# A change to a kernel

A Trainium2 kernel in raw Bass. Each change is traced through the code before it is run; then its result is given, and at the end why.

## The inputs

From the reference program:

~~~python
D_MODEL = 1024
BATCH = 1
SEQ = 256
DEPTH = 2
GRID_W = 64
CTX_LEN = 256
N_EVEN = (DEPTH + 1) // 2
N_ODD = DEPTH // 2
EPS = 1e-6
CONV_CH = D_MODEL // 2
CONV_W = 3
NA_HEADS = 8
NA_HEAD_DIM = D_MODEL // 2 // NA_HEADS
NA_DIM = NA_HEADS * NA_HEAD_DIM
WIN_H = 8
WIN_W = 16
EVEN_IN = 3 * CONV_CH + 3 * NA_DIM
EVEN_OUT = CONV_CH + NA_DIM
RET_HEADS = 4
RET_QK_DIM = D_MODEL // RET_HEADS
RET_V_DIM = 2 * RET_QK_DIM
RET_CHUNK = 128
RET_QK = RET_HEADS * RET_QK_DIM
RET_V = RET_HEADS * RET_V_DIM
ODD_IN = 2 * RET_QK + 2 * RET_V
ROPE_BASE = 10000.0
N_GROUPS = 4
EXPERTS_PER_GROUP = 8
EXPERT_HIDDEN = D_MODEL // 4
TOP_K_IN_GROUP = 2
GROUP_HIDDEN = EXPERTS_PER_GROUP * EXPERT_HIDDEN
kernel_name = 'hybrid_dit_shortconv_natten_retnet_hmoe'
_drawn_inputs = setup_inputs
def setup_inputs(seed: int = 0) -> dict:
    key = jax.random.key(seed)
    ks = jax.random.split(key, 24)
    f32 = jnp.float32
    D = D_MODEL
    def nrm(k, shape, s):
        return jax.random.normal(k, shape, f32) * s
    decay_base = -(5.0 + jnp.arange(RET_HEADS, dtype=f32)) * math.log(2.0)
    return {
        'x': nrm(ks[0], (BATCH, SEQ, D), 1.0),
        'c': nrm(ks[1], (BATCH, D), 1.0),
        'ctx': nrm(ks[2], (BATCH, CTX_LEN, D), 1.0),
        'c_ctx': nrm(ks[3], (D,), 1.0),
        'ada_w': nrm(ks[4], (DEPTH, D, 6 * D), 0.5 * D ** -0.5),
        'ada_b': nrm(ks[5], (DEPTH, 6 * D), 0.02),
        'norm1_g': 1.0 + nrm(ks[6], (DEPTH, D), 0.02),
        'norm2_g': 1.0 + nrm(ks[7], (DEPTH, D), 0.02),
        'w_in_e': nrm(ks[8], (N_EVEN, D, EVEN_IN), D ** -0.5),
        'conv_w': nrm(ks[9], (N_EVEN, CONV_W, CONV_CH), CONV_W ** -0.5),
        'na_rpb': nrm(ks[10], (N_EVEN, NA_HEADS, 2 * WIN_H - 1, 2 * WIN_W - 1), 0.1),
        'w_out_e': nrm(ks[11], (N_EVEN, EVEN_OUT, D), EVEN_OUT ** -0.5),
        'w_in_o': nrm(ks[12], (N_ODD, D, ODD_IN), D ** -0.5),
        'ret_decay_f': decay_base + nrm(ks[13], (N_ODD, RET_HEADS), 0.05),
        'ret_decay_b': decay_base + nrm(ks[14], (N_ODD, RET_HEADS), 0.05),
        'w_out_o': nrm(ks[15], (N_ODD, RET_V, D), RET_V ** -0.5),
        'router_gw': nrm(ks[16], (DEPTH, D, N_GROUPS), D ** -0.5),
        'router_gb': nrm(ks[17], (DEPTH, N_GROUPS), 0.01),
        'router_ew': nrm(ks[18], (DEPTH, D, N_GROUPS * EXPERTS_PER_GROUP), D ** -0.5),
        'router_eb': nrm(ks[19], (DEPTH, N_GROUPS * EXPERTS_PER_GROUP), 0.01),
        'moe_w1': nrm(ks[20], (DEPTH, N_GROUPS, D, GROUP_HIDDEN), D ** -0.5),
        'moe_w3': nrm(ks[21], (DEPTH, N_GROUPS, D, GROUP_HIDDEN), D ** -0.5),
        'moe_w2': nrm(ks[22], (DEPTH, N_GROUPS, GROUP_HIDDEN, D), EXPERT_HIDDEN ** -0.5),
        'final_g': 1.0 + nrm(ks[23], (D,), 0.02),
    }
def setup_inputs(seed=0):
    import zlib
    import numpy as np
    out = dict(_drawn_inputs(seed))
    spreads = {}
    factors = {'norm1_g': 3.565,
     'norm2_g': 3.814,
     'na_rpb': 36.029,
     'router_gb': 27.945,
     'router_eb': 18.453,
     'final_g': 8.645}
    for name, (base, spread) in spreads.items():
        noise = np.random.default_rng([zlib.crc32(name.encode()), seed]).standard_normal(out[name].shape)
        drawn = base * np.exp(spread * noise) if base else spread * noise
        out[name] = jnp.asarray(drawn.astype(out[name].dtype))
    for name, factor in factors.items():
        out[name] = (out[name] * factor).astype(out[name].dtype)
    return out
~~~

## The kernel

This version passes the check below. Parts that the changes do not touch are left out, as marked.

~~~python
from contextlib import ExitStack
import numpy as np
import concourse.bass as bass
from concourse import mybir
F32 = mybir.dt.float32
F32R = mybir.dt.float32r
U32 = mybir.dt.uint32
I32 = mybir.dt.int32
ALU = mybir.AluOpType
ACT = mybir.ActivationFunctionType
AX_X = mybir.AxisListType.X
P = 128
D = 1024
KC = D // P
SEQ = 256
# ... lines 16 to 32 left out
TILES = (4, 2)
# ... lines 34 to 37 left out
BANKS = 8
# ... lines 39 to 85 left out
def plan_jobs():
    jobs = {}
    n = 0
    def add(*name):
        nonlocal n
        jobs[name] = n
        n += 1
# ... lines 93 to 98 left out
    for t in range(4):
        for half in range(2):
            add("hT", 0, t, half)
# ... lines 102 to 128 left out
            add("ada", *AFTER_WO[i])
    def experts(layer):
        for t in range(TILES[layer]):
            for half in range(2):
# ... lines 133 to 138 stand in the diff
        nonlocal n
        jobs[("moe", layer)] = n
        n += EXPERTS * PER_EXPERT
    experts(0)
    for t in range(2):
# ... lines 144 to 154 stand in the diff
        for t in range(4):
            add("rv", h, t)
        for a in range(2):
            add("rs", h, a)
# ... lines 159 to 162 left out
        if h + 1 < R_HEADS:
            for t in range(2):
                add("rg", h + 1, t)
# ... lines 166 to 188 left out
A_XN = 6144
A_CONV = 8192
A_HIGH = 12288
A_TMP = 14336
# ... lines 193 to 198 stand in the diff
A_XN1 = (6144, 13824)
A_HIGH_ODD = (11264, 7680)
A_Y = (0, 2048, 4096, 8704)
def backbone(nc, ins, consts, out):
# ... lines 203 to 207 left out
    with stack:
# ... lines 209 to 212 left out
        mod_rows_d = nc.dram_tensor("mod_rows_d", [12, 2, D], F32).ap()
        h2_d = [nc.dram_tensor(f"h2_d{l}", [TILES[l] * P, D], F32).ap() for l in range(2)]
        table_d = [nc.dram_tensor(f"table_d{l}", [TILES[l] * P * EXPERTS, 1], U32).ap() for l in range(2)]
        y_d = [nc.dram_tensor(f"y_d{l}", [TILES[l] * P * 4, D // 2], F32).ap() for l in range(2)]
# ... lines 217 to 222 left out
        res = sb("res", [P, 4, D])
        hT, hT_parts = both_types("hT", [P, KC, 4 * P])
        bc_gate, gate_parts = both_types("bc_gate", [P, 2, D])
# ... lines 226 to 230 left out
        cvec = sb("cvec", [P, KC, 32])
# ... lines 232 to 234 left out
        modT = sb("modT", [P, 2, 2, KC, 2])
        stat = sb("stat", [P, 3, 4])
        rw = sb("rw", [P, KC, 36])
# ... lines 238 to 253 left out
        ident = const("ident")
        def A(at, *shape):
            n = 1
            for s in shape:
                n *= s
            v = arena[:, at:at + n]
            if len(shape) == 2:
                v = v.rearrange("p (a b) -> p a b", b=shape[1])
            if len(shape) == 3:
                v = v.rearrange("p (a b c) -> p a b c", b=shape[1], c=shape[2])
            return v
        banks = [stack.enter_context(nc.psum_tensor(f"bank{b}", [P, 512], F32)) for b in range(BANKS)]
        arrived_s = [sem(f"weights_in{s}") for s in range(RING)]
        full_s = [sem(f"psum_full{b}") for b in range(BANKS)]
        free_s = [sem(f"psum_free{b}") for b in range(BANKS)]
# ... lines 269 to 282 left out
        s_h2, s_h2_out = sem("h2_ready"), sem("h2_stored")
# ... lines 284 to 308 left out
        def bank(n):
            return banks[n % BANKS]
        def job(*name):
            return JOBS[name]
        def begin(eng, n, turn=0):
            if isinstance(turn, int):
                v = n // BANKS + 2 * turn
                if v > 0:
                    eng.wait_ge(free_s[n % BANKS], v)
            else:
                eng.wait_ge(free_s[n % BANKS], turn * 2 + n // BANKS)
        def done(eng, n, turn=0):
            eng.wait_ge(full_s[n % BANKS], turn * 2 + (n // BANKS + 1))
        def taken(eng, n, turn=0):
            eng.wait_ge(free_s[n % BANKS], turn * 2 + (n // BANKS + 1))
# ... lines 324 to 373 left out
        def high_rows(layer, k):
            if k < 4:
                return gate_parts[:, k:k + 2, :]
            at = A_HIGH + 512 * (k - 4) if layer == 0 else A_HIGH_ODD[k // 2 - 2]
# ... lines 378 to 384 left out
        def _(sp):
            sp.dma_start(crow[0:8, :], c.rearrange("a (k p) -> (a k) p", p=P)).then_inc(s_c, 16)
            sp.dma_start(crow[8:16, :], c_ctx.rearrange("(k p) -> k p", p=P)).then_inc(s_c, 16)
            sp.dma_start(con[:, :], shape_c).then_inc(s_con, 16)
            sp.dma_start(cwrow, conv_w[0].rearrange("w (k p) -> (w k) p", p=P)).then_inc(s_cw, 16)
            def ada_block(a):
                layer, q = ada_name(a)
                for m in range(4):
                    n = U_ADA[a] + m
                    room(sp, n)
                    sp.dma_start(unit(n).rearrange("p (k n) -> p k n", k=KC),
                                 ada_w[layer, :, q * D + 256 * m:q * D + 256 * m + 256].rearrange(
                                     "(k p) n -> p k n", p=P)).then_inc(arrived_s[n % RING], 16)
            for a in range(2):
                ada_block(a)
                if a == 0:
                    sp.dma_start(res[:, 0:2, :], x[0].rearrange("(t p) d -> p t d", p=P)).then_inc(s_x, 16)
                    sp.dma_start(res[:, 2:4, :], ctx_in[0].rearrange("(t p) d -> p t d", p=P)).then_inc(s_x, 16)
            def columns(w, n, col):
                room(sp, n)
                sp.dma_start(unit(n).rearrange("p (k n) -> p k n", k=KC),
                             w[0, :, col:col + 256].rearrange("(k p) n -> p k n", p=P)
                             ).then_inc(arrived_s[n % RING], 16)
            def rows(w, n, row):
                room(sp, n)
                sp.dma_start(unit(n).rearrange("p (k n) -> p k n", k=2),
# ... lines 411 to 420 left out
                ada_block(a)
            for m in range(4):
                rows(w_out_e, U_WOUT_E + m, 256 * m)
            for a in range(10, 12):
# ... lines 425 to 430 stand in the diff
                with sp.Fori(1, GROUPS) as g:
                    for m in range(24):
                        back = moe_reader(layer, m + 12) if m < 12 else moe_reader(layer, m - 12)
                        turn = (g - 1) * 2 if m < 12 else g * 2
                        done(sp, back, turn)
                        e, part = divmod(m, 3)
                        load_part(layer, g, e, part, u0 + m, g * 2)
            def load_part(layer, g, e, part, n, turn):
                u = unit(n)
                if part < 2:
# ... lines 441 to 443 left out
                    dst = u.rearrange("p (k n) -> p k n", k=KC)
# ... lines 445 to 448 left out
                sp.dma_start(dst, src).then_inc(arrived_s[n % RING], 16)
            def overflow(layer):
                sp.wait_ge(s_idx, layer + 1)
                count = sp.value_load(fullest[0:1, 0:1], min_val=0, max_val=4 * P)
                with sp.If(count > SLOTS):
                    done(sp, job("moe", layer) + EXPERTS * PER_EXPERT - 1)
                    with sp.Fori(0, TILES[layer] * P // SLOTS - 1) as b:
                        with sp.Fori(0, GROUPS) as g:
                            with sp.Fori(0, PER_GROUP) as e:
                                sp.wait_ge(ov[layer, "y"], b * EXPERTS + g * PER_GROUP + e + 1)
                                for w, place in ((moe_w1, 0), (moe_w3, 1)):
                                    sp.dma_start(
                                        unit(place).rearrange("p (k n) -> p k n", k=KC),
                                        w[layer, bass.ds(g, 1), :, bass.ds(e * HIDDEN, HIDDEN)].rearrange(
                                            "a (k p) n -> p (a k) n", p=P)).then_inc(ov[layer, "w"], 16)
                                sp.dma_start(
# ... lines 465 to 467 left out
                    sp.wait_ge(ov[layer, "y"], (TILES[layer] * P // SLOTS - 1) * EXPERTS + 1)
                    sp.wait_ge(ov[layer, "scat"], 16 * (TILES[layer] * P // SLOTS - 1) * EXPERTS)
            def load_results(layer):
                for u in range(EPI):
                    sp.wait_ge(s_scat[u], 16 * (TURNS * (layer + 1) + 1))
                for t in range(TILES[layer]):
                    sp.dma_start(A(A_Y[t], 2 * D),
# ... lines 475 to 488 left out
            for m in range(8):
                rows(w_out_o, U_WOUT_O + m, 256 * m)
# ... lines 491 to 493 left out
            for t in range(2):
                sp.wait_ge(s_fin, t + 1)
                sp.dma_start(out[0, t * P:(t + 1) * P, :], A(A_Y[t] + D, D)).then_inc(s_out, 16)
            sp.wait_ge(s_out, 32)
        @block.gpsimd
        def _(pool):
# ... lines 500 to 507 left out
            def load_ada_rows(a):
                layer, q = ada_name(a)
                for s in range(2):
                    pool.dma_start(ada_rows[s:P:32, a % 2, 0, :],
                                   ada_b[layer, q * D:(q + 1) * D].rearrange("(j n) -> j n", n=256)
                                   ).then_inc(s_ada_in[a % 2], 16)
                    if q in (1, 4):
                        g = (norm1_g if q == 1 else norm2_g)[layer]
                        pool.dma_start(ada_rows[s:P:32, a % 2, 1, :], g.rearrange("(j n) -> j n", n=256)
                                       ).then_inc(s_ada_in[a % 2], 16)
            def store_mod_rows(a):
                taken(pool, job("ada", *ada_name(a)))
                if a % 6 >= 2:
                    for s in range(2):
                        pool.dma_start(mod_rows_d[a, s].rearrange("(j n) -> j n", n=256),
                                       mod_rows[s:P:32, a % 2, :]).then_inc(s_stored[a % 2], 16)
            def broadcast(to, a, landed):
                pool.wait_ge(s_stored[a % 2], stored_value[a])
                src = bass.AP(mod_rows_d.tensor, a * 2 * D, [[0, P], [1, 2 * D]])
                pool.dma_start(to, src).then_inc(landed, 16)
            load_ada_rows(0)
            load_ada_rows(1)
            for i, d in enumerate((decay_f, decay_b)):
                pool.dma_start(dec[:, 4 * i:4 * i + 4], bass.AP(d.tensor, 0, [[0, P], [1, R_HEADS]])
                               ).then_inc(s_dec_in, 16)
# ... lines 533 to 547 stand in the diff
            def router_weights(layer):
                pool.dma_start(rw[:, :, 0:GROUPS], router_gw[layer].rearrange("(k p) n -> p k n", p=P)
                               ).then_inc(s_rw, 16)
                pool.dma_start(rw[:, :, GROUPS:36], router_ew[layer].rearrange("(k p) n -> p k n", p=P)
                               ).then_inc(s_rw, 16)
# ... lines 553 to 557 left out
            for layer in range(2):
                for m in range(TILES[layer]):
# ... lines 560 to 562 left out
            def scale_and_shift(layer):
                if layer == 0:
                    taken(pool, job("s", 4 * HEADS - 1))
                else:
                    done(pool, job("ryT", R_HEADS - 1, 1))
                broadcast(A(A_BCA, 2 * D), 6 * layer + 4, s_ab)
                broadcast(A(A_BCB, 2 * D), 6 * layer + 3, s_ab)
# ... lines 570 to 578 stand in the diff
                rows_out = nt * P * 4
                done(pool, job("rT", layer, nt - 1, 1))
                pool.wait_ge(s_h2_out, 64 if layer == 0 else 96)
                pool.wait_ge(s_idx, layer + 1)
                def gather(expert, u, copies):
# ... lines 584 to 586 left out
                    pool.indirect_dma_start(
                        A(A_XG + u * D, D)[0:SLOTS, :], None, h2_d[layer],
                        bass.IndirectOffsetOnAxis(gnow[:, u:u + 1], 0),
                        bounds_check=nt * P - 1, oob_is_err=False).then_inc(s_gath[u], 16)
                def scatter(expert, u, turn, copies):
                    taken(pool, n0 + PER_EXPERT * u + 3, turn)
# ... lines 593 to 603 left out
                if layer == 0:
                    store_mod_rows(11)
# ... lines 606 to 615 left out
            def overflow(layer):
                nt = TILES[layer]
# ... lines 618 to 620 left out
                with pool.If(count > SLOTS):
                    pool.wait_ge(s_addr, layer + 1)
                    pool.wait_ge(s_table_clear, 16 * TILES[1])
# ... lines 624 to 630 left out
                    with pool.Fori(0, passes) as b:
                        with pool.Fori(0, EXPERTS) as e:
                            n = b * EXPERTS + e
                            for half in range(2):
                                pool.dma_start(
                                    ov_table[half * SLOTS:(half + 1) * SLOTS, :],
# ... lines 637 to 641 left out
                            pool.indirect_dma_start(A(A_XG, D)[0:SLOTS, :], None, h2_d[layer],
# ... lines 643 to 650 left out
                                                    ).then_inc(ov[layer, "scat"], 16)
                            pool.wait_ge(ov[layer, "scat"], n * 16 + 16)
                            pool.sem_inc(s_pool_seen, 1)
            for a in range(5, 10):
# ... lines 655 to 662 stand in the diff
            pool.dma_start(A(A_ROPE, 4 * SEQ), ret_c[:, 6 * SEQ:RET_N]).then_inc(s_rope_in, 16)
            pool.wait_ge(s_comb, 4)
            pool.dma_start(A(A_RTAB, 6 * SEQ), ret_c[:, 0:6 * SEQ]).then_inc(s_ret_in, 16)
            done(pool, job("rv", R_HEADS - 1, 3))
# ... lines 667 to 674 stand in the diff
        @block.scalar
        def _(act):
            act.wait_ge(s_c, 32)
            act.activation(csil, crow, ACT.Silu).then_inc(s_csil, 1)
# ... lines 679 to 684 left out
            def mean_squares(tiles, squares, wait=None):
                for t in tiles:
                    if wait:
                        wait(t)
                    act.activation(squares or A(A_Y[t], D), res[:, t, :], ACT.Square, accum_out=stat[:, 0, t:t + 1]).then_inc(s_ms, 1)
# ... lines 690 to 695 left out
            idle_hT = hT[:, 4:6, :].rearrange("p a b -> p (a b)")
# ... lines 697 to 699 left out
            def high_weights(*js):
                for j in js:
                    n = split_unit(j)
                    arrived(act, n)
                    room(act, n + 2)
                    act.activation(parts(n + 2), unit(n), ACT.Copy).then_inc(arrived_s[(n + 2) % RING], 16)
            def turn_rows(layer, tiles):
                for t in tiles:
                    n = job("hT", layer, t, 0)
                    taken(act, job("modT", layer, 1))
                    done(act, n)
                    s = t // 2
                    for k in range(4):
                        ins = act.activation(hT[:, k, t * P:(t + 1) * P], bank(n)[:, k * P:(k + 1) * P], ACT.Identity,
                                             bias=modT[:, layer, 0, k, s:s + 1], scale=modT[:, layer, 1, k, s:s + 1])
                    ins.then_inc(free_s[n % BANKS], 1)
                    taken(act, n)
                    if layer:
                        act.wait_ge(s_comb, 4)
                    act.activation(gate_parts[:, :, t * P:(t + 1) * P], hT[:, 0:4, t * P:(t + 1) * P],
                                   ACT.Copy).then_inc(s_high_rows, 1)
# ... lines 721 to 723 left out
            for ch in range(4):
# ... lines 725 to 728 left out
                act.activation(A(A_CONV, 512), bank(n)[:, :], ACT.Copy).then_inc(free_s[n % BANKS], 1)
                high_weights(*((3,), (4, 5), (6, 7), (8, 9))[ch])
            for ch in range(4):
                n = job("q", ch)
                done(act, n)
                act.activation(A(A_Q, 4, 512)[:, ch, :], bank(n)[:, :], ACT.Copy).then_inc(free_s[n % BANKS], 1)
            high_weights(10, 11)
            for ch in range(4):
                n = job("k", ch)
                done(act, n)
                act.activation(A(A_K, 4, 512)[:, ch, :], bank(n)[:, :], ACT.Copy).then_inc(free_s[n % BANKS], 1)
            for t in range(4):
                n = job("v", t)
                done(act, n)
                act.activation(A(A_V, 4, 512)[:, t, :], bank(n)[:, :], ACT.Copy).then_inc(free_s[n % BANKS], 1)
            def turned(i):
# ... lines 745 to 748 left out
                act.activation(A(A_PT + (i // 2 % 2) * 1024, 4, SEQ)[:, 0:keys, (qt % 2) * P:(qt % 2 + 1) * P],
                               bank(n)[:, 0:keys * P].rearrange("p (k q) -> p k q", q=P), ACT.Copy
                               ).then_inc(free_s[n % BANKS], 1)
# ... lines 752 to 759 left out
            def expert_rows_turned(layer):
                nt = TILES[layer]
                base = 0 if layer == 0 else 4
                for tiles in NORM2_GROUPS[layer]:
                    mean_squares(tiles, A(A_SQUARES, D), wait=lambda t: act.wait_ge(s_mixed, base + t + 1))
                    roots(tiles[0], tiles[-1] + 1)
                for t in range(nt):
                    n = job("rT", layer, t, 0)
                    done(act, n)
                    act.activation(hT[:, 0:4, t * P:(t + 1) * P],
                                   bank(n)[:, :].rearrange("p (k q) -> p k q", q=P), ACT.Copy
                                   ).then_inc(free_s[n % BANKS], 1)
# ... lines 772 to 776 left out
            def experts(layer):
                n0 = job("moe", layer)
                with act.Fori(0, TURNS) as it:
                    for u in range(EPI):
# ... lines 781 to 783 left out
                        act.activation(A(A_XGT + b * 512, 512), bank(n)[:, :], ACT.Copy).then_inc(free_s[n % BANKS], 1)
# ... lines 785 to 788 left out
                        act.activation(A(A_HIDT + b * 128, 128), bank(n + 2)[:, 0:2 * SLOTS], ACT.Copy
                                       ).then_inc(free_s[(n + 2) % BANKS], 1)
            def overflow(layer):
# ... lines 792 to 794 left out
                with act.If(count > SLOTS):
                    for u in range(EPI):
                        act.wait_ge(s_scat[u], 16 * (TURNS * (layer + 1) + 1))
                    with act.Fori(0, (TILES[layer] * P // SLOTS - 1) * EXPERTS) as n:
# ... lines 799 to 810 left out
            def weigh_first(layer, t):
                act.wait_ge(s_y_in[t], 16 * (layer + 1))
                y = A(A_Y[t], D)
                act.activation(y, y, ACT.Copy, scale=gates[:, 0, t:t + 1]).then_inc(s_first, 1)
            def combined(base):
                return lambda t: act.wait_ge(s_comb, base + t + 1)
            high_weights(12, 13)
            for t in range(3):
                weigh_first(0, t)
            mean_squares(range(2), None, combined(0))
# ... lines 821 to 837 stand in the diff
                ins.then_inc(s_rexps, 1)
            tab = lambda k: A(A_RTAB + 512 * k, 512)
            for h in range(R_HEADS):
                for ch in range(2):
                    n = job("rk", h, ch)
                    done(act, n)
                    act.activation(A(A_RK, 2, 512)[:, ch, SEQ:512], bank(n)[:, SEQ:512], ACT.Copy).then_inc(s_ctx_keys, 1)
# ... lines 845 to 850 left out
                mark(act.activation(A(A_RD, 512), tab(1), ACT.Exp, scale=dec[:, 24 + h:25 + h]))
                mark(act.activation(A(A_EXP, 512), tab(2), ACT.Exp, scale=dec[:, 28 + h:29 + h]))
                act.wait_ge(s_factors, 2 * h + 1)
                mark(act.activation(A(A_RD + 512, 512), tab(0), ACT.Exp, scale=dec[:, 24 + h:25 + h],
                                    bias=dec[:, 32 + h:33 + h]))
                mark(act.activation(A(A_EXP, 512), tab(0), ACT.Exp, scale=dec[:, h:h + 1],
                                    bias=dec[:, 36 + h:37 + h]))
                if h + 1 < R_HEADS:
                    high_weights(*range(18 + 6 * h, 22 + 6 * h))
                for t in range(4):
                    n = job("rv", h, t)
                    done(act, n)
                    act.activation(A(A_RV, 4, 512)[:, t, :], bank(n)[:, :], ACT.Copy).then_inc(free_s[n % BANKS], 1)
# ... lines 864 to 872 left out
                if h + 1 < R_HEADS:
                    high_weights(22 + 6 * h, 23 + 6 * h)
                    silu_gate(h + 1)
                for t in range(2):
                    n = job("ryT", h, t)
                    done(act, n)
                    act.activation(A(A_RY, 16, SEQ)[:, 4 * h:4 * h + 4, t * P:(t + 1) * P],
                                   bank(n)[:, :].rearrange("p (k q) -> p k q", q=P), ACT.Copy
                                   ).then_inc(free_s[n % BANKS], 1)
# ... lines 882 to 890 left out
        def _(pe):
            def product(n, where, pairs, start=True, last=True, mark=True):
                for i, (stationary, moving) in enumerate(pairs):
                    ins = pe.matmul(where, stationary, moving, start=(start and i == 0), stop=(last and i == len(pairs) - 1))
                if mark:
                    ins.then_inc(full_s[n % BANKS], 1)
            def turn(n, to, what, size, mark):
                ins = pe.transpose(to, what, ident[0:size, 0:size])
                if mark:
                    ins.then_inc(full_s[n % BANKS], 1)
# ... lines 901 to 907 left out
            def ada(layer, q):
# ... lines 909 to 917 left out
                ins.then_inc(full_s[n % BANKS], 1)
# ... lines 919 to 930 left out
            def turn_rows(layer, tiles):
                for t in tiles:
                    pe.wait_ge(s_xn, 4 * layer + t + 1)
                    for half in range(2):
                        n = job("hT", layer, t, half)
                        begin(pe, n)
                        xn = A(norm_place(layer, t), D)
                        for k in range(4):
                            turn(n, bank(n)[:, k * P:(k + 1) * P], xn[:, (4 * half + k) * P:(4 * half + k + 1) * P], P, k == 3)
# ... lines 940 to 952 left out
            def by_weights(n, layer, j, c0, t0, w, to, mark=True):
                product(n, to, [p for k in range(KC) for p in three(w_parts(j, k, c0, P), row_parts(layer, k, t0, w))],
                        mark=mark)
# ... lines 956 to 1009 left out
            for ch in range(4):
                taken(pe, job("q", ch))
                taken(pe, job("k", ch))
                taken(pe, job("v", ch))
# ... lines 1014 to 1025 left out
            def mixed(k):
                return A(A_YC, 4, 512)[:, k, :] if k < 4 else hT[:, k - 4, :]
            def project_out(layer, i, u0, source, chunks, last=True):
                t, half = divmod(i, 2)
                n = job("wo", layer, t, half)
                if chunks[0] == 0:
                    begin(pe, n)
                for m in range(chunks[0] // 2, (chunks[-1] + 1) // 2):
                    arrived(pe, u0 + m)
                product(n, bank(n)[:, :],
                        [(source(k)[:, t * P:(t + 1) * P],
                          unit(u0 + k // 2)[:, D * (k % 2) + 512 * half:D * (k % 2) + 512 * half + 512])
                         for k in chunks], start=chunks[0] == 0, last=last, mark=last)
            for ch in range(4):
                taken(pe, job("ab", ch))
            for j in range(2 * HEADS):
                taken(pe, job("pv", j))
# ... lines 1043 to 1046 left out
            def route(layer):
                nt = TILES[layer]
                for t in range(nt):
                    pe.wait_ge(s_h2, (0 if layer == 0 else 4) + t + 1)
                    for half in range(2):
                        n = job("rT", layer, t, half)
                        begin(pe, n)
                        for k in range(4):
                            at = (4 * half + k) * P
# ... lines 1056 to 1070 stand in the diff
                member = A(A_ROUTE + 640, 5 * EXPERTS)
                w = (nt + 1) * EXPERTS
                product(n, bank(n)[:, 0:w], [(const("upper"), member[:, 0:w])], last=False, mark=False)
                for back in range(1, nt + 1):
                    product(n, bank(n)[:, EXPERTS * back:w], [(const("ones"), member[:, 0:w - EXPERTS * back])],
                            start=False, last=back == nt, mark=back == nt)
                n = job("table", layer)
                begin(pe, n)
                pe.wait_ge(s_hot, layer + 1)
                hot, valued = A(A_HOT, 8, SLOTS), A(A_VALUED, 8, EXPERTS)
                for i in range(2 * nt):
                    for half in range(2):
                        at = 4 * (i // nt) + i % nt
                        ins = pe.matmul(bank(n)[SLOTS * half:SLOTS * (half + 1), 0:EXPERTS], hot[:, at, :],
                                        valued[:, at, :], start=(i == 0), stop=(i == 2 * nt - 1))
                ins.then_inc(full_s[n % BANKS], 1)
            def experts(layer):
                n0 = job("moe", layer)
                u0 = (U_MOE0, U_MOE1)[layer]
                with pe.Fori(0, TURNS) as it:
                    for u in range(EPI):
                        n = n0 + PER_EXPERT * u
                        b = u % 2
                        begin(pe, n, it)
                        pe.wait_ge(s_gath[u], it * 16 + 16 * (TURNS * layer + 1))
                        pe.sem_inc(s_pe_seen, 1)
                        for k in range(KC):
                            turn(n, bank(n)[:, SLOTS * k:SLOTS * (k + 1)],
                                 A(A_XG + u * D, D)[0:SLOTS, k * P:(k + 1) * P], SLOTS, k == KC - 1)
                        begin(pe, n + 1, it)
                        arrived(pe, u0 + 3 * u, it)
                        arrived(pe, u0 + 3 * u + 1, it)
                        taken(pe, n, it)
                        for k in range(KC):
                            for w in range(2):
                                ins = pe.matmul(bank(n + 1)[SLOTS * w:SLOTS * (w + 1), 0:HIDDEN],
                                                A(A_XGT + b * 512 + SLOTS * k, SLOTS),
                                                unit(u0 + 3 * u + w)[:, 256 * k:256 * (k + 1)],
                                                start=(k == 0), stop=(k == KC - 1))
                        ins.then_inc(full_s[(n + 1) % BANKS], 1)
                        begin(pe, n + 2, it)
                        taken(pe, n + 1, it)
# ... lines 1113 to 1125 left out
                        ins.then_inc(full_s[(n + 3) % BANKS], 1)
            def overflow(layer):
# ... lines 1128 to 1132 left out
                with pe.If(count > SLOTS):
# ... lines 1134 to 1136 left out
                    with pe.Fori(0, total) as n:
                        pe.wait_ge(o("g"), n * 16 + 16)
                        pe.sem_inc(s_pe_seen, 1)
                        for k in range(KC):
                            ins = pe.transpose(banks[0][:, SLOTS * k:SLOTS * (k + 1)],
                                               A(A_XG, D)[0:SLOTS, k * P:(k + 1) * P], ident[0:SLOTS, 0:SLOTS])
# ... lines 1143 to 1145 left out
                        for k in range(KC):
                            for w in range(2):
                                ins = pe.matmul(banks[1][SLOTS * w:SLOTS * (w + 1), 0:HIDDEN],
                                                A(A_XGT + SLOTS * k, SLOTS), unit(w)[:, 256 * k:256 * (k + 1)],
                                                start=(k == 0), stop=(k == KC - 1))
# ... lines 1151 to 1153 left out
                        for k in range(2):
                            ins = pe.transpose(banks[2][:, SLOTS * k:SLOTS * (k + 1)],
                                               A(A_HID, 256)[0:SLOTS, k * P:(k + 1) * P], ident[0:SLOTS, 0:SLOTS])
                        ins.then_inc(o("p3"), 1)
                        pe.wait_ge(o("a3"), n + 1)
                        for k in range(2):
                            for w in range(2):
                                ins = pe.matmul(banks[3][SLOTS * w:SLOTS * (w + 1), :], A(A_HIDT + SLOTS * k, SLOTS),
                                                unit(2)[:, D * k + 512 * w:D * k + 512 * (w + 1)],
# ... lines 1163 to 1168 left out
            def ret_q(h):
                n = job("rq", h)
                begin(pe, n)
                weights_ready(12 + 6 * h)
                for ch in range(2):
                    by_weights(n, 1, 12 + 6 * h, P * ch, 0, SEQ, bank(n)[:, SEQ * ch:SEQ * (ch + 1)], mark=(ch == 1))
            def ret_g(h):
                weights_ready(15 + 6 * h)
                for t in range(2):
                    n = job("rg", h, t)
                    begin(pe, n)
                    by_rows(n, 1, 14 + 6 * h, t)
# ... lines 1181 to 1188 stand in the diff
                for ch in range(2):
                    n = job("rk", h, ch)
                    begin(pe, n)
                    weights_ready(13 + 6 * h)
                    by_weights(n, 1, 13 + 6 * h, P * ch, 0, 4 * P, bank(n)[:, :])
                weights_ready(17 + 6 * h)
                for t in range(4):
                    n = job("rv", h, t)
                    begin(pe, n)
                    by_rows(n, 1, 16 + 6 * h, t)
                taken(pe, job("rq", h))
                for ch in range(2):
                    taken(pe, job("rk", h, ch))
                pe.wait_ge(s_ctx_keys, 2 * (h + 1))
                for a in range(2):
                    n = job("rs", h, a)
                    begin(pe, n)
                    for b in range(2):
                        kt = 2 * a + b
                        product(n, bank(n)[:, SEQ * b:SEQ * (b + 1)],
                                [(A(A_RK, 2, 512)[:, ch, kt * P:(kt + 1) * P], A(A_RQ, 2, SEQ)[:, ch, :])
                                 for ch in range(2)], mark=(b == 1))
                if h + 1 < R_HEADS:
                    ret_q(h + 1)
                for t in range(4):
                    taken(pe, job("rv", h, t))
                for a in range(2):
                    taken(pe, job("rs", h, a))
                for t in range(2):
                    n = job("ro", h, t)
                    begin(pe, n)
                    product(n, bank(n)[:, :], [(A(A_RD, 4, SEQ)[:, kt, t * P:(t + 1) * P], A(A_RV, 4, 512)[:, kt, :])
# ... lines 1221 to 1223 left out
                else:
                    for hh in range(h):
                        for t in range(2):
                            taken(pe, job("ryT", hh, t))
                    project_out(1, 0, U_WOUT_O, turned_out, range(12), last=False)
                for t in range(2):
                    n = job("ryT", h, t)
                    begin(pe, n)
                    taken(pe, job("ro", h, t))
# ... lines 1233 to 1243 left out
        def _(dve):
# ... lines 1245 to 1253 left out
            dve.tensor_copy(cvec[:, :, 0:2], bank(n)[:, 0:16].rearrange("p (s k) -> p k s", s=2)).then_inc(free_s[n % BANKS], 1)
            n = job("cwT")
            done(dve, n)
            dve.tensor_copy(cwT[:, :], bank(n)[:, 0:12]).then_inc(free_s[n % BANKS], 1)
# ... lines 1258 to 1267 left out
            ts(dec[:, 32:40], dec[:, 24:32], float(SEQ), None, ALU.mult).then_inc(s_dec, 1)
# ... lines 1269 to 1271 left out
            def reciprocal_roots(a, b):
# ... lines 1273 to 1275 left out
                ts(stat[:, 0, a:b], stat[:, 0, a:b], 1.0 / D, EPS, ALU.mult, ALU.add).then_inc(s_rstd, 1)
# ... lines 1277 to 1283 left out
            def mod_block(layer, q):
                a = 6 * layer + q
                n = job("ada", layer, q)
                rows = mod_rows[:, a % 2, :]
# ... lines 1288 to 1294 left out
                if q in (1, 4):
                    step(stt(rows, bank(n)[:, 0:256], 1.0, bias, ALU.add, ALU.add))
                    tt(rows, rows, ada_rows[:, a % 2, 1, :], ALU.mult).then_inc(free_s[n % BANKS], 1)
                else:
                    tt(rows, bank(n)[:, 0:256], bias, ALU.add).then_inc(free_s[n % BANKS], 1)
            def mod_columns(layer, q):
                n = job("modT", layer, q)
                done(dve, n)
                dve.tensor_copy(modT[:, layer, q, :, :].rearrange("p (j h) s -> p h j s", h=2),
                                bank(n)[:, 0:256].rearrange("p (h j r) -> p h j r", h=2, j=4)[:, :, :, 0:2]
                                ).then_inc(free_s[n % BANKS], 1)
# ... lines 1306 to 1314 left out
            def turn_rows(layer, t):
                n = job("hT", layer, t, 1)
                s = t // 2
                if t == 0:
                    taken(dve, job("modT", layer, 1))
                done(dve, n)
                for k in range(4):
                    ins = ts(hT[:, 4 + k, t * P:(t + 1) * P], bank(n)[:, k * P:(k + 1) * P],
                             modT[:, layer, 1, 4 + k, s:s + 1], modT[:, layer, 0, 4 + k, s:s + 1], ALU.mult, ALU.add)
                ins.then_inc(free_s[n % BANKS], 1)
                taken(dve, n)
                cols = slice(t * P, (t + 1) * P)
                for k in (4, 6):
                    ins = dve.tensor_copy(high_rows(layer, k)[:, :, cols], hT[:, k:k + 2, cols])
                step(ins)
                dve.wait_ge(s_high_rows, 4 * layer + t + 1)
                for k in (4, 6, 0, 2):
                    ins = tt(hT_parts[:, k:k + 2, cols], hT[:, k:k + 2, cols], high_rows(layer, k)[:, :, cols],
                             ALU.subtract)
                ins.then_inc(s_rows, 1)
            def low_weights(*js):
                for j in js:
                    n = split_unit(j)
                    arrived(dve, n + 2)
                    tt(parts(n), unit(n), parts(n + 2), ALU.subtract).then_inc(s_low, 1)
# ... lines 1340 to 1350 left out
            for ch in range(4):
# ... lines 1352 to 1354 left out
                tt(padded[:, :, 1:SEQ + 1], A(A_CONV, 2, SEQ), bank(n)[:, :].rearrange("p (s t) -> p s t", s=2),
                   ALU.mult).then_inc(free_s[n % BANKS], 1)
# ... lines 1357 to 1362 left out
                tt(A(A_YC, 4, 512)[:, ch, :], total.rearrange("p s t -> p (s t)"), bank(n)[:, :], ALU.mult
                   ).then_inc(free_s[n % BANKS], 1)
# ... lines 1365 to 1376 left out
            def attention_scores(i):
# ... lines 1378 to 1383 left out
                if qt < 2:
# ... lines 1385 to 1387 left out
                    ts(p[:, SEQ:512], bank(n)[:, SEQ:512], scale, None, ALU.mult).then_inc(free_s[n % BANKS], 1)
                else:
                    ts(p, bank(n)[:, 0:SEQ], scale, None, ALU.mult).then_inc(free_s[n % BANKS], 1)
# ... lines 1391 to 1397 left out
            def head_out(j):
# ... lines 1399 to 1402 left out
                dve.tensor_copy(hT[b:b + HEAD_DIM, h // 2, s * SEQ:(s + 1) * SEQ], bank(n)[b:b + HEAD_DIM, 0:SEQ]
                                ).then_inc(free_s[n % BANKS], 1)
# ... lines 1405 to 1417 left out
            def add_mixer(layer, i):
                t, half = divmod(i, 2)
# ... lines 1420 to 1423 left out
                tt(tmp, bank(n)[:, :], bc_gate[:, t // 2, cols], ALU.mult).then_inc(free_s[n % BANKS], 1)
                taken(dve, n)
                ins = tt(res[:, t, cols], res[:, t, cols], tmp, ALU.add)
                if half == 0:
# ... lines 1428 to 1430 left out
            def modulated(layer, t):
                h2 = A(A_H2[layer] + t * D, D)
                step(stt(h2, res[:, t, :], stat[:, 2, t:t + 1], A(A_BCA + t // 2 * D, D), ALU.mult, ALU.mult))
                tt(h2, h2, A(A_BCB + t // 2 * D, D), ALU.add).then_inc(s_h2, 1)
            def h2_turned(layer, t):
                n = job("rT", layer, t, 1)
                done(dve, n)
                dve.tensor_copy(hT[:, 4:8, t * P:(t + 1) * P], bank(n)[:, :].rearrange("p (k q) -> p k q", q=P)
                                ).then_inc(free_s[n % BANKS], 1)
            def route(layer):
                nt = TILES[layer]
# ... lines 1442 to 1466 left out
                def wide(v, k):
                    return v.unsqueeze(2).to_broadcast([P, nt, k])
                def pick(hot, cand, values, best, idx, k):
                    step(tt(cand, values, wide(best, k), ALU.is_lt))
# ... lines 1471 to 1476 stand in the diff
                   rb[:, :].unsqueeze(1).to_broadcast([P, nt, 36]), ALU.add).then_inc(free_s[n % BANKS], 1)
                taken(dve, n)
                step(dve.tensor_reduce(m0, logit[:, :, 0:GROUPS], AX_X, ALU.max))
                tt(gap, logit[:, :, 0:GROUPS], wide(m0, GROUPS), ALU.subtract).then_inc(s_gap, 1)
# ... lines 1481 to 1523 left out
                stt(place, ranks, float(EXPERTS), const("idx_expert").unsqueeze(1).to_broadcast([P, nt, EXPERTS]),
                    ALU.mult, ALU.add).then_inc(free_s[n % BANKS], 1)
                n = job("table", layer)
                done(dve, n)
                ts(table[:, :], bank(n)[:, 0:EXPERTS], float(NO_ID), None, ALU.add).then_inc(free_s[n % BANKS], 1)
# ... lines 1529 to 1538 left out
            def experts(layer):
                n0 = job("moe", layer)
                with dve.Fori(0, TURNS) as it:
                    for u in range(EPI):
# ... lines 1543 to 1545 left out
                        tt(A(A_HID + b * 256, 256)[0:SLOTS, :], bank(n + 1)[SLOTS:P, 0:HIDDEN],
                           A(A_SL + b * 256, 256)[0:SLOTS, :], ALU.mult).then_inc(free_s[(n + 1) % BANKS], 1)
                        done(dve, n + 3, it)
                        dve.wait_ge(s_scat[u], it * 16 + 16 * (TURNS * layer + 1))
                        dve.tensor_copy(A(A_YS + u * 512, 512), bank(n + 3)[:, :]).then_inc(free_s[(n + 3) % BANKS], 1)
            def overflow(layer):
# ... lines 1552 to 1554 left out
                with dve.If(count > SLOTS):
                    with dve.Fori(0, (TILES[layer] * P // SLOTS - 1) * EXPERTS) as n:
                        dve.wait_ge(o("ix"), n * 32 + 32)
                        ts(ov_idx[0:SLOTS, 0:1], ov_table[0:SLOTS, :], 1, None, ALU.logical_shift_right)
                        ts(ov_idx[:, 1:2], ov_table[:, :], 2.0, const("half"), ALU.mult, ALU.add).then_inc(o("idx"), 1)
# ... lines 1560 to 1562 left out
            def combine(layer, t):
                dve.wait_ge(s_gate, 32 * (layer + 1))
                dve.wait_ge(s_first, 4 * layer + t + 1)
                y = A(A_Y[t], 2, D)
# ... lines 1567 to 1590 left out
            low_weights(12, 13)
            combine(0, 0)
            combine(0, 1)
            reciprocal_roots(0, 2)
            normed(1, 0)
            normed(1, 1)
            combine(0, 2)
# ... lines 1598 to 1608 stand in the diff
                ra, rb_ = A(A_RTMP, SEQ), A(A_RTMP + SEQ, SEQ)
                step(tt(ra, ps, rope(ch, 0), ALU.mult))
                step(tt(rb_[0:64, :], ps[64:128, :], rope(ch, 1)[0:64, :], ALU.mult))
                ins = tt(rb_[64:128, :], ps[0:64, :], rope(ch, 1)[64:128, :], ALU.mult)
                step(ins)
                ins = tt(to, ra, rb_, ALU.add)
                if last:
                    ins.then_inc(free_s[n % BANKS], 1)
                    taken(dve, n)
                else:
                    step(ins)
            def rotate_q(h):
                n = job("rq", h)
                done(dve, n)
# ... lines 1623 to 1631 stand in the diff
                    n = job("rk", h, ch)
                    done(dve, n)
                    dve.wait_ge(s_ctx_keys, 2 * h + ch + 1)
                    rotate(A(A_RK, 2, 512)[:, ch, 0:SEQ], bank(n)[:, 0:SEQ], ch, n, True)
                dk, e = A(A_RD, 512), A(A_EXP, 512)
# ... lines 1637 to 1644 left out
                if h + 1 < R_HEADS:
                    low_weights(*range(18 + 6 * h, 22 + 6 * h))
                for a in range(2):
# ... lines 1648 to 1650 left out
                    stt(d, bank(n)[:, :], float(R_QK) ** -0.5, d, ALU.mult, ALU.mult).then_inc(free_s[n % BANKS], 1)
                if h + 1 < R_HEADS:
                    rotate_q(h + 1)
                for t in range(2):
# ... lines 1655 to 1661 left out
                    taken(dve, job("rg", h, t))
                    stt(g, bank(n)[:, :], soft[:, 6 + t:7 + t], g, ALU.mult, ALU.mult).then_inc(free_s[n % BANKS], 1)
                if h + 1 < R_HEADS:
                    low_weights(22 + 6 * h, 23 + 6 * h)
# ... lines 1666 to 1690 left out
def kernel(**inputs):
# ... lines 1692 to 1697 left out
    def declare(name, a):
        arrays[name] = a
        return nc.dram_tensor(name, a.shape, _mybir.dt.from_np(a.dtype), kind="ExternalInput").ap()
# ... lines 1701 to 1711 left out
~~~

## The check

Each version is built for the chip and then run in the instruction-level simulator with its race detector on. The run must end, and the outputs must be finite and agree with the reference within bounds. A version can fail by a data race, a semaphore race, a deadlock, NaN or inf, wrong values, a read of memory that it has not written, or a refusal by the build. The simulator fills memory that was never written with NaN and refuses most reads of bytes that still belong to an earlier tile. The race detector takes semaphore waits and drains, with what follows from them, as order. Queue order serves between TensorE's matmuls and transposes, except in the row-tile case below; on another engine it does not order a compute instruction's write after an earlier compute instruction's read, whatever the distance. It also counts as data races, when nothing orders them, two engines on one PSUM bank and 32-partition quadrant, reads included; two matmuls from different row tiles of one tiling mode into one bank and quadrant; and two Pool instructions in which different Q7 cores both read or both write the same 16 partitions, the cores being counted from each operand's start partition. A wait on an engine's compute instruction covers its earlier compute instructions. Most reads of SBUF or PSUM bytes last written under another tensor's name are refused, padding included.

## Change 1, to the kernel above

~~~diff
--- before.py
+++ after.py
@@ -133,6 +133,7 @@
                 add("rT", layer, t, half)
             if layer == 0 and t == 1:
                 add("ada", 1, 5)
+        add("logitsT", layer)
         add("logits", layer)
         add("ranks", layer)
         add("table", layer)
@@ -144,11 +145,11 @@
         for half in range(2):
             add("hT", 1, t, half)
     add("rq", 0)
-    for t in range(2):
-        add("rg", 0, t)
     for t in range(2, 4):
         for half in range(2):
             add("hT", 1, t, half)
+    for t in range(2):
+        add("rg", 0, t)
     for h in range(R_HEADS):
         for c in range(2):
             add("rk", h, c)
@@ -193,6 +194,7 @@
 A_H2 = (4096, 10496)
 A_XG, A_XGT, A_YS, A_SL, A_HID, A_HIDT, A_ROUTE = 4096, 8192, 9216, 11264, 11776, 12288, 12544
 A_SQUARES = 13312
+A_LOGITS = 8192
 A_HOT, A_VALUED = 9216, 10240
 A_RQ, A_RK, A_RV, A_RG, A_RY, A_RD = 0, 512, 1536, 3584, 4608, 8704
 A_RTAB, A_ROPE, A_RTMP, A_RG_ODD, A_EXP = 9728, 12288, 13312, 13824, 14848
@@ -425,6 +427,11 @@
                 ada_block(a)
             def moe_stream(layer, u0):
                 for m in range(24):
+                    if m == (0, 6)[layer]:
+                        for t in range(TILES[layer]):
+                            sp.wait_ge(s_h2, 4 * layer + t + 1)
+                            sp.dma_start(h2_d[layer][t * P:(t + 1) * P, :], A(A_H2[layer] + t * D, D)
+                                         ).then_inc(s_h2_out, 16)
                     room(sp, u0 + m) if m < RING else done(sp, moe_reader(layer, m - RING))
                     e, part = divmod(m, 3)
                     load_part(layer, 0, e, part, u0 + m, 0)
@@ -533,15 +540,17 @@
             for a in range(2):
                 store_mod_rows(a)
                 load_ada_rows(a + 2)
+            for a in range(2, 4):
+                store_mod_rows(a)
+                load_ada_rows(a + 2)
             for r in range(ROWS):
                 for i in range(ROWS):
                     src = bass.AP(rpb_rev.tensor, (i - r + 7) * 31 - 48, [[1, GRID_W], [15 * 31, HEADS], [1, GRID_W]])
                     dst = A(A_BIAS + (r // 2) * 2048, HEADS, ROWS, GRID_W)[
                         GRID_W * (r % 2):GRID_W * (r % 2) + GRID_W, :, i, :]
                     pool.dma_start(dst, src).then_inc(s_bias, 16)
-            for a in range(2, 5):
-                store_mod_rows(a)
-                load_ada_rows(a + 2)
+            store_mod_rows(4)
+            load_ada_rows(6)
             gate_rows = bc_gate[:, :, :].rearrange("p s d -> p (s d)")
             done(pool, job("v", 3))
             broadcast(gate_rows, 2, s_gate)
@@ -570,9 +579,6 @@
             def second_gate(layer):
                 pool.wait_ge(s_mixed, 4 if layer == 0 else 6)
                 broadcast(gate_rows, 6 * layer + 5, s_gate)
-            def store_h2(layer, t):
-                pool.wait_ge(s_h2, (0 if layer == 0 else 4) + t + 1)
-                pool.dma_start(h2_d[layer][t * P:(t + 1) * P, :], A(A_H2[layer] + t * D, D)).then_inc(s_h2_out, 16)
             def experts(layer):
                 nt = TILES[layer]
                 n0 = job("moe", layer)
@@ -655,8 +661,6 @@
                 store_mod_rows(a)
                 load_ada_rows(a + 2)
             scale_and_shift(0)
-            for t in range(TILES[0]):
-                store_h2(0, t)
             store_mod_rows(10)
             experts(0)
             overflow(0)
@@ -667,8 +671,6 @@
             broadcast(gate_rows, 8, s_gate)
             router_weights(1)
             scale_and_shift(1)
-            store_h2(1, 0)
-            store_h2(1, 1)
             experts(1)
             overflow(1)
             pool.dma_start(A(A_SQUARES, D), bass.AP(final_g.tensor, 0, [[0, P], [1, D]])).then_inc(s_fin_g, 16)
@@ -821,17 +823,17 @@
             roots(0, 2)
             weigh_first(0, 3)
             turn_rows(1, range(2))
-            high_weights(14, 15)
             mean_squares(range(2, 4), None, combined(0))
             roots(2, 4)
-            high_weights(16, 17)
+            high_weights(14, 15)
             def silu_gate(h):
                 for t in range(2):
                     n = job("rg", h, t)
                     done(act, n)
                     act.activation(ret_gate(h)[:, t, :], bank(n)[:, :], ACT.Silu).then_inc(free_s[n % BANKS], 1)
+            turn_rows(1, range(2, 4))
+            high_weights(16, 17)
             silu_gate(0)
-            turn_rows(1, range(2, 4))
             acts = [0]
             def mark(ins):
                 acts[0] += 1
@@ -1056,15 +1058,27 @@
                             turn(n, bank(n)[:, k * P:(k + 1) * P], A(A_H2[layer] + t * D, D)[:, at:at + P], P, k == 3)
                     if layer == 0 and t == 1:
                         ada(1, 5)
-                n = job("logits", layer)
+                n = job("logitsT", layer)
                 begin(pe, n)
                 pe.wait_ge(s_rw, 64 * (layer + 1))
                 for t in range(nt):
                     for half in range(2):
                         taken(pe, job("rT", layer, t, half))
+                w = nt * P // 2
+                for k in range(KC):
+                    for half in range(2):
+                        ins = pe.matmul(bank(n)[64 * half:64 * half + 36, 0:w], rw[:, k, :],
+                                        hT[:, k, w * half:w * (half + 1)], start=(k == 0), stop=(k == KC - 1))
+                ins.then_inc(full_s[n % BANKS], 1)
+                n = job("logits", layer)
+                begin(pe, n)
+                taken(pe, job("logitsT", layer))
                 for t in range(nt):
-                    product(n, bank(n)[:, 64 * t:64 * t + 36],
-                            [(hT[:, k, t * P:(t + 1) * P], rw[:, k, :]) for k in range(KC)], mark=(t == nt - 1))
+                    half, at = divmod(t, nt // 2)
+                    rows = slice(64 * half, 64 * half + 36)
+                    ins = pe.transpose(bank(n)[:, 64 * t:64 * t + 36], A(A_LOGITS, SEQ)[rows, at * P:(at + 1) * P],
+                                       ident[rows, rows])
+                ins.then_inc(full_s[n % BANKS], 1)
                 n = job("ranks", layer)
                 begin(pe, n)
                 pe.wait_ge(s_members, layer + 1)
@@ -1181,8 +1195,8 @@
             turn_rows(1, range(2))
             rows_ready(1, range(2))
             ret_q(0)
+            turn_rows(1, range(2, 4))
             ret_g(0)
-            turn_rows(1, range(2, 4))
             rows_ready(1, range(2, 4))
             turned_out = lambda k: A(A_RY, 16, SEQ)[:, k, :]
             for h in range(R_HEADS):
@@ -1471,6 +1485,13 @@
                     step(stt(cand, cand, BIG, idx.unsqueeze(1).to_broadcast([P, nt, k]), ALU.mult, ALU.add))
                     step(dve.tensor_reduce(m3, cand, AX_X, ALU.min))
                     step(tt(hot, cand, wide(m3, k), ALU.is_equal))
+                n = job("logitsT", layer)
+                done(dve, n)
+                w = nt * P // 2
+                for half in range(2):
+                    rows = slice(64 * half, 64 * half + 36)
+                    ins = dve.tensor_copy(A(A_LOGITS, SEQ)[rows, 0:w], bank(n)[rows, 0:w])
+                ins.then_inc(free_s[n % BANKS], 1)
                 n = job("logits", layer)
                 done(dve, n)
                 tt(logit, bank(n)[:, 0:64 * nt].rearrange("p (t c) -> p t c", c=64)[:, :, 0:36],
@@ -1598,11 +1619,10 @@
             combine(0, 3)
             turn_rows(1, 0)
             turn_rows(1, 1)
-            low_weights(14, 15)
             reciprocal_roots(2, 4)
             normed(1, 2)
             normed(1, 3)
-            low_weights(16, 17)
+            low_weights(14, 15)
             tab = lambda k: A(A_RTAB + 512 * k, 512)
             rope = lambda ch, k: A(A_ROPE + (2 * ch + k) * SEQ, SEQ)
             def rotate(to, ps, ch, n, last):
@@ -1623,9 +1643,10 @@
                 for ch in range(2):
                     rotate(A(A_RQ, 2, SEQ)[:, ch, :], bank(n)[:, SEQ * ch:SEQ * (ch + 1)], ch, n, ch == 1)
             dve.wait_ge(s_rope_in, 16)
-            rotate_q(0)
             turn_rows(1, 2)
             turn_rows(1, 3)
+            rotate_q(0)
+            low_weights(16, 17)
             dve.wait_ge(s_ret_in, 16)
             for h in range(R_HEADS):
                 for ch in range(2):
~~~

### Trace

1. The hunks in order.
- plan_jobs: new job `logitsT` before `logits`; every later job number rises by one per layer, so banks (`n % 8`) shift.
- plan_jobs: `rg,0,t` moves behind `hT,1,2..3`.
- New arena place `A_LOGITS = 8192`, 256 floats.
- SP `moe_stream`: stores of h2 to `h2_d` at m=0 (layer 0) and m=6 (layer 1); waits `s_h2`, increments `s_h2_out`.
- Pool: mod rows 2, 3 are stored before the bias DMAs.
- Pool: `store_h2` and its calls are removed (three hunks).
- ACT: `high_weights(14,15)`, `(16,17)`, `turn_rows(1, 2..3)` and `silu_gate(0)` are reordered.
- PE `route`: logits are computed transposed into bank `logitsT`, then turned back by `pe.transpose` into bank `logits`.
- PE: `turn_rows(1, 2..3)` before `ret_g(0)`.
- DVE `route`: copy of `logitsT` to `A_LOGITS`.
- DVE: `low_weights` and `rotate_q(0)` move later.

2. Job numbers. `begin`, `done` and `taken` derive bank and count from n, and every job still gets one full and one free increment. `logitsT` gets full from the last matmul and free from the last copy. The loop rule `turn * 2` means 16 jobs per turn, two for each bank, whatever n0 is. The PE order (hT 0,1; rq; hT 2,3; rg) equals the new plan order. The overflow path uses banks 0 to 3 by fixed number behind its own waits, part of which are left out.

3. The `logitsT` matmuls. Layer 0: nt=4, w=256; layer 1: nt=2, w=128. The stationary operand is `rw[:, k, :]`, 128 by 36. Half 0 writes partitions 0..35 (quadrants 0, 1), half 1 writes 64..99 (quadrants 2, 3). Does the `start` of half 1 at k=0 clear the bits of half 0? The Trainium skill, "PSUM — Partial Sum Buffer", states that the first matmul clears the bank only on the quadrants it writes, and that groups in different quadrants are independent. Quadrants {0,1} and {2,3} are disjoint, so both sums over k=0..7 accumulate. Both operands start at partition 0, so these are column tiles of one row tile. The waits on `s_rw` and on all `rT` jobs still precede the reads of `rw` and `hT`.

4. The DVE copy. It follows `done(dve, n)` and reads rows 0..35 and 64..99, columns 0:w, exactly what was written. The free increment on the second copy covers the first. PE's `taken(pe, job("logitsT", layer))` orders the transposes after both copies, and they read only the copied rows.

5. Who else holds arena 8192..8447? In layer 0, h2 spans 4096..8191 and ends just below. In layer 1, h2 spans 10496..12543. `A_XGT` = 8192 is written by ACT in `experts`, after `done` on an expert job, which PE issues after the `logits` transposes. In layer 0 `A_CONV` was last used long before `s_h2`. In layer 1 `A_RY` spans 4608..8703 and covers it; its readers are the `wo` matmuls, which precede the `logitsT` matmuls on PE, so the wait on `logitsT` full covers them. Layer-0 expert reads of `A_XGT` are earlier PE work as well. The values of `A_BCA` and `A_BCB` are left out. No clash appears in the printed lines.

6. The transposes, values. Layer 0: `divmod(t, 2)` gives (0,0), (0,1), (1,0), (1,1). Half 1, column c, is token 256+c, so t=2 reads tokens 256..383 and t=3 reads 384..511. Layer 1: `divmod(t, 1)` gives (0,0), (1,0); t=1 reads rows 64..99, columns 0:128, tokens 128..255. The output is [128, 36] at column 64t, as the DVE reader expects. `ident[64:100, 64:100]` is an identity block, and it starts at the same partition as the data. The mapping holds.

7. The transposes, bank use. For half 0 both operands start at SBUF partition 0 with 36 rows; for half 1 both start at partition 64. The Trainium skill, "TensorE: Matmul & The Clock Gate", states that the row tile comes from the partition where the operands start. So layer 0 issues t=0, 1 from row tile 0 and t=2, 3 from row tile 64, all with 36 rows and 128 output partitions, hence one tiling mode. All four write `bank(n)[:, 64*t:64*t+36]`: one bank, all four quadrants. Is anything placed between t=1 and t=2? The loop holds only `pe.transpose`; the single `then_inc` stands after the loop and no wait or drain is inside. The PSUM page states that different row tiles may not access one bank at once, that disjoint columns do not help, and that software must synchronise them. The check excludes queue order across row tiles. The passing code never met this case in the printed lines: `turn` uses `ident[0:size, 0:size]` and its halves at `SLOTS * half` are output partitions, that is column tiles. The pair t=1, t=2 in layer 0 is unordered on every schedule, and so is t=0, t=1 in layer 1. This is a bank conflict.

8. The h2 stores on SP. `s_h2` reaches 1..4 in layer 0 and 5..6 in layer 1, matching `4*layer+t+1`. `s_h2_out` totals 64, then 96, as Pool waits. The gather into `A_XG` (4096, over h2 of layer 0) still follows `pool.wait_ge(s_h2_out, 64)`. Can SP block something that `s_h2` needs? At layer 0, m=0 follows `w_out_e` and ada blocks 10 and 11, so all mixer and modulation weights are issued. Pool's `scale_and_shift(0)` does not wait on SP's later work. At layer 1, `w_out_o` precedes the stream, and units m=0..5 wait for `room`, freed by PE work before `s_h2`. The body of `room` is left out. The removed Pool waits on `s_h2` are implied by `done(pool, rT last)` in `experts`; `store_mod_rows(10)` carries its own `taken`.

9. Pool reorder. The bias DMAs now wait behind `taken(pool, ada 2)` and `ada 3`. These need ada rows 2, 3, loaded earlier. A cycle could arise if the attention scores came before ada block 3; those lines are left out. The `s_stored` and `s_ada_in` counts keep their order.

10. Layer-1 reorder. ACT: roots(2,4), high 14,15, turn_rows(2,3), high 16,17, silu. DVE: normed 2,3, low 14,15, turn_rows 2,3, rotate_q, low 16,17. PE `turn_rows` needs `s_xn`, which DVE gives first. The banks of `hT,1,2..3` need jobs eight earlier, which precede `rq,0`. `ret_g(0)` needs low 15, already given. `rg,0,0` is five after `rq,0`; the job eight after `rq,0` is `rk,0,1`, and `rotate_q(0)` frees it without needing later PE work. No cycle shows.

11. Weighing. Steps 2 to 6 and 8 to 10 close or rest on lines left out. Step 7 is certain on every schedule and is met in layer 0's `route`, before any layer-1 reorder. The operands start at partitions 0 and 64, which are legal tile positions, so a refusal by the build is less likely. The forecast is a data race on the `logits` bank between transposes t=1 and t=2.

Verdict before the run: it fails with a data race (chance of passing: 14 in 100).

### Result

The version failed with a data race.

~~~text
PsumBankConflict: PSUM bank conflict (core 0): PE WRITE(bank3) and the earlier PE WRITE(bank3) both use PSUM bank 3, partitions 0-31, and nothing orders them: the earlier instruction is PE instruction #1292 and engine PE is only synchronized with PE instructions through #1290. PSUM collision: two Tensor Engine matmuls from different row tiles (stationary operands at SBUF partitions 0 and 64, tiling mode 64x128) write the same PSUM bank quadrant (partitions 0-127 and 0-127) without ordering. The PE array runs different row tiles of one tiling mode concurrently; on trn2 this is NRT error 1004 (PSUM_COLLISION) at 4 or more fp32 columns per matmul and silently wrong sums at 1-2 columns.
Prior Instruction I-3846 :  PE Matmult out=[dt.float32@bank3_set+64:[[512, 128], [1, 36]]] in=[dt.float32@con_set:[[501, 36], [1, 36]], dt.float32@arena_set+8320:[[15360, 36], [1, 128]]] start_tensor_calc=True stop_tensor_calc=True is_transpose=True tile_size=(64, 128) tile_position=(0, 0) 
Current Instruction I-3847 :  PE Matmult out=[dt.float32@bank3_set+128:[[512, 128], [1, 36]]] in=[dt.float32@con_set+32128:[[501, 36], [1, 36]], dt.float32@arena_set+991232:[[15360, 36], [1, 128]]] start_tensor_calc=True stop_tensor_calc=True is_transpose=True tile_size=(64, 128) tile_position=(64, 0) 
~~~

## Trying a fix

Step 7 found this. Instructions I-3846 and I-3847 are layer 0's transposes t=1 (`bank3` + 64, tile position (0, 0)) and t=2 (+ 128, position (64, 0)). A repair must give every transpose one row tile; moving half 1 to partitions 0..35 in the DVE copy does so in both layers without a new wait.

~~~diff
--- before.py
+++ after.py
@@ -1075,8 +1075,6 @@
                 taken(pe, job("logitsT", layer))
                 for t in range(nt):
-                    half, at = divmod(t, nt // 2)
-                    rows = slice(64 * half, 64 * half + 36)
-                    ins = pe.transpose(bank(n)[:, 64 * t:64 * t + 36], A(A_LOGITS, SEQ)[rows, at * P:(at + 1) * P],
-                                       ident[rows, rows])
+                    ins = pe.transpose(bank(n)[:, 64 * t:64 * t + 36], A(A_LOGITS, 512)[0:36, t * P:(t + 1) * P],
+                                       ident[0:36, 0:36])
                 ins.then_inc(full_s[n % BANKS], 1)
                 n = job("ranks", layer)
@@ -1491,5 +1489,5 @@
                 for half in range(2):
                     rows = slice(64 * half, 64 * half + 36)
-                    ins = dve.tensor_copy(A(A_LOGITS, SEQ)[rows, 0:w], bank(n)[rows, 0:w])
+                    ins = dve.tensor_copy(A(A_LOGITS, 512)[0:36, w * half:w * (half + 1)], bank(n)[rows, 0:w])
                 ins.then_inc(free_s[n % BANKS], 1)
                 n = job("logits", layer)
~~~

All transposes now start at SBUF partition 0, so queue order serves between them. Token 128t lies at column 128t because half 1 is placed from column w. The staging area grows to 8192..8703 in layer 0, which is exactly the first `A_XGT` buffer, written only after later PE work; left-out places may still overlap it. The copy from partition 64 to 0 resembles moves in `rotate`. The larger risk is the reordering in layer 1 and on Pool, which may hide a second fault. Chance of passing: 77 in 100.

The patched version passed the check.

The run confirms that with all `logits` transposes in one row tile the check is quiet, and that the left-out lines allow arena 8192..8703 here, on which the forecast had to guess; the patched version was not run on a chip. The patch cures the fault and adds no wait. One row tile is not the only repair, although the try says that a repair must give one: a wait between the row tiles' writes, or a separate PSUM bank for each row tile, would also remove the conflict (neither was run). It gives up 256 more staging columns in layer 0. The reordered hunks passed only together with it, none tested alone.

## Why change 1 failed

The deciding rule is in the Trainium skill, "PSUM — Partial Sum Buffer": two TensorE writes from different row tiles of one tiling mode into one bank and quadrant need synchronisation, and disjoint columns do not help. Error 1004 was measured at 4 or more fp32 columns per matmul. Each write here has 36, so a chip would be exposed too (not run). Before the change, `product` formed the logits from `hT` and `rw` operands starting at partition 0, so queue order was enough.

The trace in hindsight. Step 7 decided it and holds: the run reported its layer 0 pair. Its layer 1 pair was not reached in the failing run and is absent from the patched version. Steps 2 (overflow waits), 5 (`A_BCA`, `A_BCB`), 8 (`room`, the call of `moe_stream`), 9 (PE order of the ada blocks) and 10 (`s_xn`, `weights_ready`) rested on left-out lines. The patched version keeps those hunks and passes, which settles these doubts in the simulator only, and there only for the paths that ran (nothing printed shows that the overflow path did); its `A_LOGITS` even spans 8192..8703 in layer 0. Step 11's doubt about a refusal is settled: the build accepted operands at partition 64.

To carry over. When new matmuls or PE transposes slice their SBUF operands at different start partitions (such as 0 and 64), list the PSUM bank and quadrants each one writes. Writes from different row tiles of one tiling mode into one bank quadrant need a wait between them, because PE queue order does not cover them; where the writes can go to separate banks or come from one row tile, no such wait is needed.
